# A change to a kernel

A Trainium2 kernel in Tile. Each change is traced through the code before it is run; then its result is given, and at the end why.

## The inputs

From the reference program:

~~~python
D_MODEL = 1024
BATCH = 1
SEQ = 2048
DEPTH = 1
DEC_BATCH = 1
DEC_SEQ = 32
PAST_LEN = 128
CHUNK = 64
WINDOW = 128
WINDOW_CHUNKS = WINDOW // CHUNK
N_HEADS = 8
N_KV_HEADS = 2
HEAD_DIM = 64
GROUP = N_HEADS // N_KV_HEADS
ATTN_DIM = N_HEADS * HEAD_DIM
KV_DIM = N_KV_HEADS * HEAD_DIM
CONV_DIM = 512
CONV_WIDTH = 3
PLE_DIM = 256
ROPE_THETA = 10000.0
EPS = 1e-6
NEG = -1e30
SPLIT_SIZES = (ATTN_DIM, KV_DIM, KV_DIM, ATTN_DIM, CONV_DIM, CONV_DIM, CONV_DIM, CONV_DIM, D_MODEL, D_MODEL)
IN_DIM = 2 * ATTN_DIM + 2 * KV_DIM + 4 * CONV_DIM + 2 * D_MODEL
kernel_name = "hybrid_swa_sink_shortconv_stream_step"
_drawn_inputs = setup_inputs
def setup_inputs(seed: int = 0) -> dict:
    key = jax.random.key(seed)
    ks = jax.random.split(key, 20)
    f32 = jnp.float32
    L = min(WINDOW, PAST_LEN)
    nrm = lambda k_, shape, s: jax.random.normal(k_, shape, f32) * s
    return {
        "x_prompt": nrm(ks[0], (BATCH, SEQ, D_MODEL), 1.0),
        "x_sample": nrm(ks[1], (DEC_BATCH, DEC_SEQ, D_MODEL), 1.0),
        "p_prompt": nrm(ks[2], (DEPTH, BATCH, SEQ, PLE_DIM), 1.0),
        "p_sample": nrm(ks[3], (DEPTH, DEC_BATCH, DEC_SEQ, PLE_DIM), 1.0),
        "cache_k": nrm(ks[4], (DEPTH, DEC_BATCH, L, N_KV_HEADS, HEAD_DIM), 1.0),
        "cache_v": nrm(ks[5], (DEPTH, DEC_BATCH, L, N_KV_HEADS, HEAD_DIM), 1.0),
        "state_conv": nrm(ks[6], (DEPTH, DEC_BATCH, CONV_WIDTH - 1, CONV_DIM), 1.0),
        "ln_g": 1.0 + nrm(ks[7], (DEPTH, D_MODEL), 0.05),
        "w_in": nrm(ks[8], (DEPTH, D_MODEL, IN_DIM), D_MODEL ** -0.5),
        "q_norm_g": 1.0 + nrm(ks[9], (DEPTH, HEAD_DIM), 0.05),
        "k_norm_g": 1.0 + nrm(ks[10], (DEPTH, HEAD_DIM), 0.05),
        "sink": nrm(ks[11], (DEPTH, N_HEADS), 0.5),
        "conv_w": nrm(ks[12], (DEPTH, CONV_WIDTH, CONV_DIM), CONV_WIDTH ** -0.5),
        "w_attn_out": nrm(ks[13], (DEPTH, ATTN_DIM, D_MODEL), ATTN_DIM ** -0.5),
        "w_conv_out": nrm(ks[14], (DEPTH, CONV_DIM, D_MODEL), CONV_DIM ** -0.5),
        "w_o": nrm(ks[15], (DEPTH, D_MODEL, D_MODEL), D_MODEL ** -0.5),
        "w_ple_gate": nrm(ks[16], (DEPTH, D_MODEL, D_MODEL), D_MODEL ** -0.5),
        "w_ple_proj": nrm(ks[17], (DEPTH, PLE_DIM, D_MODEL), PLE_DIM ** -0.5),
    }
def setup_inputs(seed=0):
    import zlib
    import numpy as np
    out = dict(_drawn_inputs(seed))
    spreads = {}
    factors = {'q_norm_g': 8.0, 'sink': 64.0}
    for name, (base, spread) in spreads.items():
        noise = np.random.default_rng([zlib.crc32(name.encode()), seed]).standard_normal(out[name].shape)
        drawn = base * np.exp(spread * noise) if base else spread * noise
        out[name] = __import__('jax').numpy.asarray(drawn.astype(out[name].dtype))
    for name, factor in factors.items():
        out[name] = (out[name] * factor).astype(out[name].dtype)
    return out
~~~

## The kernel

This version passes the check below. Parts that the changes do not touch are left out, as marked.

~~~python
from contextlib import ExitStack
import concourse.bass as bass
import concourse.tile as tile
from concourse import mybir
from concourse._compat import with_exitstack
F32 = mybir.dt.float32
F32R = mybir.dt.float32r
AF = mybir.ActivationFunctionType
ALU = mybir.AluOpType
AX = mybir.AxisListType
P = 128
D = 1024
TP = 2048
TS = 32
TT = TP + TS
KT = 8
HALVES = [(0, 512), (1024, 528)]
QM = 528
BLOCKS = [(0, 512), (512, 512), (1024, 528), (1552, 528)]
T3 = 1536
TILES = [(P * i, P) for i in range(12)] + [(T3, TS)] + [(T3 + TS + P * i, P) for i in range(4)]
W = 532
NV = 10
NC = 2 * P + 34
WB = 5
WARM = 5
AHEAD = 2
KP = 41
FIRST = 6
SECOND = 4
EPS = 1e-6
SCALE = 0.125
UQ, UGA, UC, UM, UY, UO, UPG, UPP = 0, 6, 10, 26, 42, 50, 58, 66
@with_exitstack
def tile_hybrid_stream_step(ctx: ExitStack, tc: tile.TileContext, x, xT, pT, wu, consts, rope, ckT, cv_dup,
                            ck_raw, cv_raw, yT, kpo, vpo, cpo, kso, vso, cso):
    nc = tc.nc
    add, sub, mul = ALU.add, ALU.subtract, ALU.mult
    const = ctx.enter_context(tc.tile_pool(name="const", bufs=1))
    wp = ctx.enter_context(tc.tile_pool(name="wp", bufs=WB))
    tp = ctx.enter_context(tc.tile_pool(name="tp", bufs=14))
    dram = ctx.enter_context(tc.tile_pool(name="dram", bufs=1, space=bass.MemoryType.DRAM))
    psp = ctx.enter_context(tc.tile_pool(name="psp", bufs=8, space=bass.MemoryType.PSUM))
# ... lines 44 to 46 left out
        return psp.tile([P, 512], F32, tag="ps", name=name)
    def tmp(name, dt=F32, cols=W):
        return tp.tile([P, cols], dt, tag="t", name=name)
    def scratch(name, cols=TT):
        return dram.tile([P, cols], F32, tag=name, name=name)
# ... lines 52 to 66 left out
    now, fin, seq, events = [0.0], [0.0], [0], []
    busy = {"V": 0.0, "S": 0.0, "G": 0.0, "Y": 0.0}
    live = {"ps": 0, "P": 0, "ph": 0, "qs": 0, "q": 0, "r": 0, "z": 0, "ga": 0, "tmp": 0, "wf": 0, "k": 0, "kx": 0, "v": 0}
    limit = {"ps": 8, "P": 2, "ph": 1, "qs": 1, "q": 1, "r": 1, "z": 1, "ga": 2, "tmp": 14, "wf": 8, "k": KP, "kx": 20, "v": NV // 2 - 1}
# ... lines 71 to 78 left out
    def cost(key, op, kw):
        if op == "dma_start":
            return 0.9 if kw.get("accum_op") is not None else 0.57 if key == "G" else 0.42
        n = size(kw["out"])
        if key == "T":
            return max(0.109, 0.00044 * n + 0.0064)
        if key == "S":
            return 0.2 + 0.00082 * n + (0.13 if kw.get("accum_out") is not None else 0.0)
        if key == "G":
            return 2.03 if kw.get("op") == ALU.pow else 0.35 + 0.0021 * n
# ... lines 89 to 91 left out
    class Engine:
        def __init__(self, key, engine):
            self.key, self.engine = key, engine
        def __getattr__(self, op):
            f = getattr(self.engine, op)
            def call(**kw):
                us = cost(self.key, op, kw)
                if self.key == "T":
                    now[0] += us
                    end = now[0]
                else:
                    busy[self.key] = end = max(busy[self.key], now[0]) + us
                if op == "dma_start":
                    if wire[0] is None:
                        end += 6.6 if kw.get("accum_op") is not None else 5.2
# ... lines 107 to 109 left out
                fin[0] = max(fin[0], end)
                return f(**kw)
            return call
    eV, eS, eG, eT, eY = [Engine(*x) for x in (("V", nc.vector), ("S", nc.scalar), ("G", nc.gpsimd), ("T", nc.tensor),
                                           ("Y", nc.sync))]
    def at(us, fn, need=None, rank=0):
        events.append((us, rank, seq[0], fn, need or {}))
# ... lines 117 to 120 left out
    def fits(need):
        return all(busy[n] <= now[0] + 0.35 if t == "@" else live[t] + n + (max(banks[0], floor[0]) if t == "ps" else 0) <= limit[t]
# ... lines 123 to 127 left out
    def go(g, us=None, need=None, rank=0):
        def step():
            fin[0] = now[0]
            try:
                need = next(g)
            except StopIteration:
                return
            if need is None:
                at(fin[0] - 0.1, step, None, rank)
            else:
                at(fin[0] + SEM, step, need, rank)
        at(now[0] if us is None else us, step, need, rank)
    def due():
        while True:
            for e in sorted((e for e in events if e[0] <= now[0]), key=order[0]):
                if fits(e[4]):
                    break
# ... lines 145 to 150 left out
    def idle(us=0.1):
        now[0] += us
        due()
    def restart():
        assert not events
        now[0], banks[0], wire[0] = 0.0, 0, None
        for x in (busy, live):
# ... lines 158 to 160 left out
    z_q = dram.tile([P, 6, TT], F32, tag="z_q", name="z_q")
    z_ga = dram.tile([P, 4, TT], F32, tag="z_ga", name="z_ga")
    z_at = dram.tile([P, 4, TT], F32, tag="z_at", name="z_at")
# ... lines 164 to 167 left out
    def split(hi, lo, src):
        nc.scalar.copy(out=hi, in_=src)
        nc.vector.tensor_tensor(out=lo, in0=src, in1=hi.bitcast(F32), op=sub)
    def split_half(hi, lo, src):
        nc.scalar.activation(out=hi, in_=src, func=AF.Copy, scale=0.5)
        nc.vector.scalar_tensor_tensor(out=lo, in0=src, scalar=0.5, in1=hi.bitcast(F32), op0=mul, op1=sub)
# ... lines 174 to 178 left out
    G = len(groups)
# ... lines 180 to 182 left out
    steps.append([(0, 0, 6)])
# ... lines 184 to 212 left out
    for i in range(G):
        steps += [[(0, i, 7)], [(0, i, 5)]]
        steps += [[(0, i + 1, 6)]] if i + 1 < G else [[seconds.pop(0)] for _ in range(2)]
        steps += [[(0, i, 3)], [(0, i, 4)]]
        while begun <= i + AHEAD and begun < G:
            steps += [[(0, begun, p)] for p in ((1,) if begun < FIRST + SECOND else (1, 2))]
            begun += 1
# ... lines 220 to 240 stand in the diff
    for s in steps:
        for s_ in s:
            key = ("s", *s_) if len(s_) == 3 else ("l", *s_[1:3], tile_of(s_[1], s_[3]))
            if key not in worder:
# ... lines 245 to 251 stand in the diff
    WS = {7: 0, 5: 1, 6: 2, 3: 3}
    raw_of, made, used = {}, [], [0]
    raws = [0]
    ahead, raws_ahead = [4], [2]
    def quad(name):
        return wp.tile([P, 4, P], F32, tag="wf", name=name, bufs=8)
    def load_quad(u, s, name):
        t = quad(name)
        nc.sync.dma_start(out=t, in_=wu[u, :, 4 * s:4 * s + 4, :])
        return t
    sums = {}
    def make_sums(g):
        _, _, u1, u2 = groups[g]
        a11, a21, a22, a12 = [load_quad(u, s, f"a{g}_{i}") for i, (u, s) in
                              enumerate(((u1, 0), (u2, 0), (u2, 1), (u1, 1)))]
        sc = quad(f"sc{g}")
        nc.vector.tensor_tensor(out=sc, in0=a11, in1=a21, op=add)
        nc.vector.tensor_tensor(out=a21, in0=a21, in1=a22, op=add)
        nc.vector.tensor_tensor(out=a11, in0=a11, in1=a21, op=add)
        nc.vector.tensor_tensor(out=a12, in0=a12, in1=a11, op=add)
# ... lines 272 to 288 stand in the diff
        if key[0] == "pp":
            return UPP + key[2] // 2, key[2] % 2
        if key[0] == "B" and key[4] not in WS:
            u = key[2] + key[3]
            return {1: (u, 0), 2: (u, 1), 4: (u + 4, 1)}[key[4]]
        return None
    def load_w(i):
        key = worder[i]
        if key[0] == "q":
            return load_quad(key[2], key[3], f"wr{i}")
        if key[0] == "pp":
# ... lines 300 to 302 left out
        _, h, g, p = key
        _, _, u1, u2 = groups[g]
        if p in (1, 2):
            return load_quad(u1, p - 1, f"wr{i}")
        if h == 0:
            if g not in sums:
                make_sums(g)
            return sums[g].pop(p)
# ... lines 311 to 313 left out
        nc.sync.dma_start(out=t, in_=wsum[g][:, WS[p]])
        return t
    quads_of = {}
    def load_second(g, p, name):
# ... lines 318 to 320 left out
        nc.sync.dma_start(out=t, in_=wsum[g][:, WS[3]])
        return t
    def load_set(gs, p, t, i):
# ... lines 324 to 326 left out
        elif len(gs) == 1:
            d[1] = quad(f"wr{i}")
            nc.gpsimd.tensor_tensor(out=d[1][:, 0:2], in0=d[0][:, 0::2], in1=d[0][:, 1::2], op=add)
        elif t == 1:
# ... lines 331 to 333 left out
            for o, v, w in ((d[1][:, 0:2], a[:, 0::2], b[:, 0::2]), (b[:, 0::2], b[:, 0::2], b[:, 1::2]),
                            (d[1][:, 2:4], a[:, 0::2], b[:, 0::2]), (d[3], a[:, 1::2], d[1][:, 2:4])):
                (nc.vector if p == 2 else nc.gpsimd).tensor_tensor(out=o, in0=v, in1=w, op=add)
            del d[0]
        return d[t] if t == 0 else d.pop(t)
    gone = [0]
    def prefetch(upto):
        upto = min(upto, len(worder))
        while len(made) < upto:
            i = len(made)
            while raws[0] < min(i + raws_ahead[0], len(worder)):
                raw_of[raws[0]] = load_w(raws[0])
                raws[0] += 1
            w = wp.tile([P, 2, 4, P], F32R, tag="w", name=f"w{i}")
            n = 2 if worder[i][0] == "l" and worder[i][3] == (3 if len(worder[i][1]) == 2 else 1) else 4
            split(w[:, 0, :n], w[:, 1, :n], raw_of.pop(i)[:, :n])
            made.append(w)
    def next_w(key):
        i = used[0]
        assert worder[i] == key, (worder[i], key)
        used[0] += 1
        prefetch(gone[0] + ahead[0])
        return made[i]
# ... lines 357 to 360 left out
    def row(name, dt=F32):
        return kp.tile([P, QM], dt, tag="k", name=name)
    def xrow(name, dt=F32):
        return xp.tile([P, QM], dt, tag="x", name=name)
    def pair(name, of=row):
        return of(f"{name}_h", F32R), of(f"{name}_l", F32R)
    def x_split(h, p, k, q, src):
        X[p, k] = pair(f"x{h}_{p}_{k}", xrow if p in (3, 4) or (p == 5 and (k >= 2 or h)) else row)
        split(X[p, k][0][:, :q], X[p, k][1][:, :q], src[:, :q])
    def rms_rows(name, q, mean):
        tiles = [(o, min(P, q - o)) for o in range(0, q, P)]
# ... lines 372 to 381 left out
        for i, (o, n) in enumerate(tiles):
            nc.tensor.transpose(out=rps[o // 512][:, o % 512:o % 512 + n], in_=dg[:n, i], identity=ident[:n, :n])
        nc.scalar.copy(out=rb[:, :min(q, 512)], in_=rps[0][:, :min(q, 512)])
        if q > 512:
            nc.scalar.copy(out=rb[:, 512:q], in_=rps[1][:, :q - 512])
        return rb
    def mean_of_tokens(name, t0):
        def mean(tiles, rs):
# ... lines 390 to 392 left out
            for i, (o, n) in enumerate(tiles):
# ... lines 394 to 397 left out
            nc.vector.scalar_tensor_tensor(out=rs[:, :m], in0=ms[:, 0, :m], scalar=EPS, in1=ms[:, 1, :m],
                                           op0=add, op1=add)
# ... lines 400 to 408 left out
    B, T = {}, {}
# ... lines 410 to 498 left out
    def consume(h, g, r, j, t, pss):
        kind, n, _, _ = groups[g]
# ... lines 501 to 597 left out
        ps = s.pop(b) if q in "BDC" else s[b]
# ... lines 599 to 629 left out
        elif groups[gs[0]][0] in ("Cu", "Bg"):
# ... lines 631 to 637 left out
    def run(todo):
# ... lines 639 to 645 left out
        for key in todo:
# ... lines 647 to 653 left out
        for (h, g, _), pss in zip(todo, banks):
# ... lines 655 to 657 left out
            def copy(name):
                t = tmp(f"{name}{h}_{g}")
                for ps, (c0, cn) in zip(pss, subs):
                    nc.scalar.copy(out=t[:, c0:c0 + cn], in_=ps[:, :cn])
                return t
# ... lines 663 to 715 left out
    def hilo0(h, lo, src, key, after=None):
        yield {"@": "S"}
        eS.copy(out=h, in_=src)
# ... lines 719 to 726 left out
        eY.dma_start(out=t[:, :512], in_=pT[k * P:(k + 1) * P, 512 * b:512 * b + 512])
# ... lines 728 to 732 left out
        eY.dma_start(out=raw, in_=wu[UPP + h // 2, :, 4 * (h % 2):4 * (h % 2) + 4, :])
# ... lines 734 to 737 left out
        eY.dma_start(out=cst, in_=consts)
# ... lines 739 to 742 left out
        eY.dma_start(out=v[:, :q0], in_=xT[k * P:(k + 1) * P, j * q0:(j + 1) * q0])
# ... lines 744 to 761 left out
        tiles = [(o, P) for o in range(0, q0, P)]
# ... lines 763 to 782 left out
        eS.copy(out=rb[:, :q0], in_=rps[:, :q0])
# ... lines 784 to 811 left out
        T[k] = xrow(f"T1_{k}")
# ... lines 813 to 831 left out
    def sums0():
# ... lines 833 to 837 left out
        sc = quad("sc0")
# ... lines 839 to 850 left out
        _, h, g, p = worder[i]
        t = quad(f"wr{i}")
        eY.dma_start(out=t, in_=wu[groups[g][2], :, 4 * (p - 1):4 * p, :])
# ... lines 854 to 864 left out
        eS.copy(out=w[:, 0], in_=src)
# ... lines 866 to 885 left out
    def wait0(keys, ps=0):
        n = 0
        while not all(k in have0 for k in keys) or live["ps"] + ps > 8:
# ... lines 889 to 895 left out
    def product0(bn):
        b, n = bn
        live["ps"] += 1
        ps = bank(f"pp{b}_{n}")
# ... lines 900 to 909 left out
        go(evict0(b, n, ps), now[0] + SEM, {"tmp": 1, "@": "S"}, -1)
    def evict0(b, n, ps):
        t = tmp(f"pp{b}_{n}")
# ... lines 913 to 918 left out
    def step0(todo):
        p = todo[0][2]
        pss = []
        for key in todo:
# ... lines 923 to 927 left out
            pss.append(s["b" if p == 2 else "a"][0])
        i0 = used[0]
        used[0] += len(todo)
        for k in range(4):
            wait0([(p, k)])
            x = X[p, k]
            for j, ps in enumerate(pss):
                wait0([("w", i0 + j)])
                w = made[i0 + j]
                for e, (a, r) in enumerate(((0, 0), (0, 1), (1, 0))):
# ... lines 938 to 940 left out
        for j, key in enumerate(todo):
            free("w")
            early = p == 2 and key[1] >= FIRST
            go(after0(key, pss[j]), now[0] + SEM,
               {"k" if early else "tmp": 1, "@": "S"} if early or p in (1, 6) else {"@": "V"}, -1)
    def after0(key, ps):
        h, g, p = key
        s = st[h, g]
        if p in (1, 6):
            t = s["s1" if p == 1 else "u2"] = tmp(f"s{p}_{g}")
            eS.copy(out=t[:, :q0], in_=ps[:, :q0])
            return
        if g >= FIRST:
            s["s2"] = row(f"s2_0_{g}")
            eS.copy(out=s["s2"][:, :q0], in_=ps[:, :q0])
# ... lines 956 to 959 left out
        t = s.pop("s1")
        eV.tensor_tensor(out=t[:, :q0], in0=ps[:, :q0], in1=t[:, :q0], op=add)
# ... lines 962 to 964 left out
        kind, n = groups[g][:2]
        if kind == "z":
            eG.dma_start(out=z_q[:, n, :q0], in_=t[:, :q0])
        elif kind == "ga":
# ... lines 969 to 972 left out
            eV.scalar_tensor_tensor(out=th[:, :q0], in0=th[:, :q0], scalar=1.0, in1=t[:, :q0], op0=add, op1=mul)
# ... lines 974 to 984 left out
    with tc.manual_schedule():
        warm = row("warm")
# ... lines 987 to 990 left out
        now[0] = 0.9
        free("k")
        due()
        while fill and fill[0][0][0] == 0:
            wait0(fill[0][1])
            if fill and fill[0][0][0] == 0:
                product0(fill.pop(0)[0])
        for todo in steps[:NS - 1]:
            step0(todo)
        while fill:
            wait0(fill[0][1])
            if fill:
                product0(fill.pop(0)[0])
        step0(steps[NS - 1])
        while events or todo_loads:
            idle()
            if not (set(live) - {"w", "tmp", "ps", "k"} and events) and not todo_loads and not events:
                break
    raws[0] = len(made)
    ahead[0] = WB
    gone[0] = used[0]
    at_step = {x: i for i, todo in enumerate(steps) for x in todo}
    refills = {}
    pairs_ = [gs for gs in sets if len(gs) == 2]
    for p, at_ in ((2, (0, G - 1, 2)), (1, (1, pairs_[1], 2, "E")), (6, (1, pairs_[3], 2, "E")), (7, (1, pairs_[5], 2, "E")),
                 (5, (1, pairs_[7], 2, "E")), (3, (1, pairs_[9], 2, "E")), (4, (1, sets[0][1], 6))):
# ... lines 1017 to 1023 stand in the diff
            continue
        if todo[0][:2] == (0, 0) and todo[0][2] in (3, 4):
            make_x(todo[0][2])
        run(todo)
        if todo[0] == (1, G - 1, 6):
            conv_rows(0)
# ... lines 1030 to 1034 left out
        if todo[0] in sums_at:
            quad_sums(*sums_at[todo[0]])
# ... lines 1037 to 1054 left out
    VH, VL = atile([P, NV, P], "VH"), atile([P, NV, P], "VL")
# ... lines 1056 to 1062 left out
    def sink_attention(name, ng, lhs, krhs, cn, e_out, norm, keys, sk, done, last, lag):
        GG = 2 * ng
        SS = []
        for kv in range(2):
# ... lines 1067 to 1071 left out
            SS.append(s)
        if last:
            free("qs")
        yield {}
        for kv in range(2):
            eS.copy(out=SS[kv][:, :ng, cn:cn + 1], in_=sk[:, kv * ng:(kv + 1) * ng].unsqueeze(2))
# ... lines 1078 to 1102 left out
        fin[0] += lag
# ... lines 1104 to 1106 left out
        for q0 in range(0, len(keys), 512 // w):
            qs = keys[q0:q0 + 512 // w]
            pp = bank(f"PT_{name}_{q0}")
            for i, (ins, kp_, vh, vl) in enumerate(qs):
                for j, src in enumerate(ins):
                    eT.transpose(out=pp[:kp_, i * w + j * P:i * w + (j + 1) * P], in_=src, identity=ident)
# ... lines 1113 to 1116 left out
            while i < len(qs):
                e = i
                while e < len(qs) and qs[e][1] == qs[i][1]:
                    e += 1
                n = qs[i][1]
                parts.append((ph[:n, i * w:e * w], pl[:n, i * w:e * w], pp[:n, i * w:e * w]))
                i = e
            pts += [(ph[:n, i * w:(i + 1) * w], pl[:n, i * w:(i + 1) * w], vh[:n], vl[:n])
                    for i, (_, n, vh, vl) in enumerate(qs)]
        yield {}
        free("P")
        for h, _, src in parts:
            eS.copy(out=h, in_=src)
        yield {}
        for x, (h, lo, src) in enumerate(parts):
            if x:
                yield None
            eV.tensor_tensor(out=lo, in0=src, in1=h.bitcast(F32), op=sub)
# ... lines 1135 to 1149 left out
    def attention(e):
# ... lines 1151 to 1160 left out
        eY.dma_start(out=zq[:, :, :n], in_=z_q[:, 0:4, cols])
        zkv = tmp(f"zkv{b}_{i}", cols=256).rearrange("p (j c) -> p j c", j=2)
        eY.dma_start(out=zkv[:, :, :n], in_=z_q[:, 4:6, cols])
        cs = sm.tile([P, 2, 64], F32, tag="cs", name=f"cs{b}_{i}")
        eY.dma_start(out=cs[:n], in_=rope[cols])
# ... lines 1166 to 1176 left out
        fin[0] = now[0]
# ... lines 1178 to 1187 left out
        fin[0] = max(fin[0], ab_done)
# ... lines 1189 to 1203 left out
        for h, _, src in vs:
# ... lines 1205 to 1217 left out
        for h, lo, src in vs:
            eV.tensor_tensor(out=lo, in0=src, in1=h.bitcast(F32), op=sub)
        fin[0] = busy["V"]
# ... lines 1221 to 1225 left out
        fin[0] = max(pow_done, busy["V"])
# ... lines 1227 to 1251 left out
        qs = sm.tile([P, nch, 2, 4, ch], F32R, tag="qs", name=f"qs{b}_{i}", bufs=1)
        src = pqt.rearrange("p (j a) -> p j a", j=4)[:, :, :n].rearrange("p j (c t) -> p c j t", c=nch)
        half = [(slice(64 * kv, 64 * kv + 64), slice(64 - 64 * kv, 128 - 64 * kv), kv) for kv in range(2)]
        eS.copy(out=kh, in_=pk2)
        for r, _, kv in half:
# ... lines 1257 to 1268 left out
        atile_ = sm.tile([P, 4, P], F32, tag="at", name=f"at{b}_{i}")
# ... lines 1270 to 1289 left out
        def chunk(c):
            m = 8 * b + 2 * i + c
            lo = max(0, 2 - m)
            w0 = (2 * i + c) * 64
            E = sm.tile([P, 2, 2, 194], F32, tag="E", name=f"E{m}")
            Pb = sm.tile([P, 2, 3, 2, 64], F32, tag="P", name=f"P{m}")
# ... lines 1296 to 1326 left out
        while b not in ac_open:
# ... lines 1328 to 1330 left out
    ac_open = {0, 1}
# ... lines 1332 to 1334 left out
    def hilo(scale, h, lo, src, nt, key, release=None):
        h, lo, src = h[:, :nt], lo[:, :nt], src[:, :nt]
# ... lines 1337 to 1357 left out
        eS.copy(out=KSH[:, :, 0:P], in_=kc)
# ... lines 1359 to 1367 left out
    def load_rows(u, name, src, b):
        t0, nt = blk(b)[:2]
        u[name] = (row if name == "tk" else tmp)(f"{name}{b}_{u['n']}")
        eY.dma_start(out=u[name][:, :nt], in_=src[:, t0:t0 + nt])
    units = []
    def unit(b, n, name, ws_, act, loads, done):
        units.append(dict(b=b, n=n, kind=name, name=f"{name}{b}_{n}", w=ws_, act=act, loads=loads, done=done, got=0))
    def put(dst, t, b, then=None):
        t0, nt = blk(b)[:2]
        eY.dma_start(out=dst[:, t0:t0 + nt], in_=t[:, :nt])
# ... lines 1378 to 1381 left out
    def done_yB(u, ps, c0, cn, end):
        tb, b = u["tb"], u["b"]
        eV.scalar_tensor_tensor(out=tb[:, c0:c0 + cn], in0=tb[:, c0:c0 + cn], scalar=1.0, in1=ps[:, :cn],
                               op0=add, op1=mul)
        yield {}
        banks[0] -= 1
        if end:
            go(put(z_t[1][u["n"]], tb, b, drop()))
    def done_pp(u, ps, c0, cn, end):
        eS.mul(out=u["pp"][:, c0:c0 + cn], in_=ps[:, :cn], mul=0.5)
        yield {}
        banks[0] -= 1
        if end:
            go(put(z_pp[u["n"]], u["pp"], u["b"], drop()))
    mT, rT = {}, {}
    F, XB = {}, {}
    def done_yA(u, ps, c0, cn, end):
        b, n, tk = u["b"], u["n"], u["tk"]
        t0, nt = blk(b)[:2]
        eV.scalar_tensor_tensor(out=tk[:, c0:c0 + cn], in0=tk[:, c0:c0 + cn], scalar=1.0, in1=ps[:, :cn],
                               op0=add, op1=mul)
# ... lines 1403 to 1406 left out
        if "tc" in u:
            eV.tensor_tensor(out=tk[:, :nt], in0=tk[:, :nt], in1=u["tc"][:, :nt], op=add)
        else:
            eG.dma_start(out=tk[:, :nt], in_=z_t[1][n][:, t0:t0 + nt], accum_op=add)
# ... lines 1411 to 1413 left out
        F[b // 2, UO, n // 4, b % 2, n % 4] = tk
    def big_x(s, x, scale):
        m = blk(2 * s)[1]
        def wait(ps, k):
            while not all(("XB", s, x, v, k) in have for v in ps):
# ... lines 1419 to 1421 left out
        for p in BO[x]:
            for k in range(4):
                q = [(s, x, i, j, k) for i, j in {1: [(0, 0)], 2: [(1, 0)], 6: [(1, 1), (0, 1)], 4: [(1, 0)]}.get(p, [])]
                while not all(v in F for v in q):
                    yield {}
                yield from wait({6: (1,), 5: (7, 6) if x == UPG else (7, 6, 2), 4: (2, 6)}.get(p, ()), k)
                b11, b12, b21, b22 = [F.get((s, x, i, j, k)) for i in range(2) for j in range(2)]
# ... lines 1429 to 1431 left out
                elif p == 6:
# ... lines 1433 to 1436 left out
                elif p == 7:
                    src = b12
                elif p == 5:
                    src, release = b12, lambda: free("k")
                    neg(src, b11, b22)
                    if x == UO:
                        neg(b21, b11, b21)
                    yield {}
                    if x == UO:
                        free("k")
                elif p == 3:
                    src, release = b22, lambda: free("k")
                elif x == UO:
# ... lines 1450 to 1457 left out
                go(hilo(scale, *XB[s, x, p, k], src, m, ("XB", s, x, p, k), release))
                yield {}
    big = {(s, x, n): {} for s in range(2) for x in (UO, UPG) for n in range(4)}
    def big_done(u, pss):
# ... lines 1462 to 1465 left out
        def copy(t):
            for ps, c0, cn in pss:
                eS.copy(out=t[:, c0:c0 + cn], in_=ps[:, :cn])
            return t
        def combine_(o, t, op):
            for ps, c0, cn in pss:
                eV.tensor_tensor(out=o[:, c0:c0 + cn], in0=t[:, c0:c0 + cn], in1=ps[:, :cn], op=op)
        def drop_banks():
            banks[0] -= len(pss)
        while not all(("e", s, x, n, v) in have for v in BIG_AFTER.get((x, p), ())):
            yield {}
        end = None
# ... lines 1478 to 1485 stand in the diff
            t, c12 = row(f"c21_{name}"), g["c12"]
            g["c21"] = t
            for ps, c0, cn in pss:
                eV.scalar_tensor_tensor(out=t[:, c0:c0 + cn], in0=ps[:, :cn], scalar=-1.0, in1=c12[:, c0:c0 + cn],
                                       op0=mul, op1=sub)
        elif p == 5:
            t = (row if x == UO else tmp)(f"c22_{name}")
            combine_(t, g["c21"], sub)
            end = 1, 1, t, "tmp"
        elif p == 3:
            combine_(g["c12"], g["c12"], add)
            end = 0, 1, g["c12"], "k"
        else:
            combine_(g["c21"], g["c21"], sub)
# ... lines 1500 to 1506 stand in the diff
    def big_end(u, i, j, t, tag):
        s, x, n = u["s"], u["x"], u["n"]
        k = n + 4 * i
        t0, m = blk(2 * s + j)[:2]
        t, cols = t[:, :m], slice(t0, t0 + m)
        if x == UO:
            eG.dma_start(out=t, in_=xT[k * P:(k + 1) * P, cols], accum_op=add)
            yield {}
            eY.dma_start(out=z_r[k][:, cols], in_=t)
            yield {}
            F[s, UPG, i, j, n] = t
# ... lines 1518 to 1520 left out
        while u["got"] > now[0]:
            yield {}
        eV.scalar_tensor_tensor(out=t, in0=t, scalar=1.0, in1=u["pp"][:, :m], op0=add, op1=mul)
        if "rs" in u:
            eV.tensor_tensor(out=t, in0=t, in1=u["rs"][:, :m], op=add)
        yield {}
        free("tmp", 1 + ("rs" in u))
        if "rs" not in u:
            eG.dma_start(out=t, in_=z_r[k][:, cols], accum_op=add)
            yield {}
# ... lines 1531 to 1537 stand in the diff
    def big_unit(s, x, n, p):
        i, j = {1: (0, 0), 2: (0, 0), 7: (1, 1), 5: (1, 1), 3: (0, 1), 6: (1, 0), 4: (1, 0)}[p]
        loads = []
        if x == UPG and p in (5, 3, 2, 4):
            loads = [("pp", z_pp[n + 4 * i])]
            if s and (n == 3 and p in (2, 4) or p == 4):
                loads.append(("rs", z_r[n + 4 * i]))
        units.append(dict(b=2 * s + j, n=n, p=p, x=x, s=s, kind="B", name=f"b{s}{x}_{n}_{p}", w=[("B", s, x, n, p)],
                          act=[()] * 4, loads=loads, got=0))
    def run_big(u):
        s, x, n, p = u["s"], u["x"], u["n"], u["p"]
# ... lines 1549 to 1555 stand in the diff
        if fresh:
            pss = []
            for e, (c0, cn) in enumerate(subs):
                while banks[0] + live["ps"] >= 8:
                    idle()
                banks[0] += 1
                pss.append((bank(f"b{s}{x}_{n}_{p}_{e}"), c0, cn))
# ... lines 1563 to 1568 left out
        for y, (ps, c0, cn) in enumerate(pss):
            for k in range(4):
                while ("XB", s, x, p, k) not in have or w_ready.get(wi, 1e9) > now[0]:
                    idle()
                hi, lo = [v[:, k] for v in W2[wi]]
                xh, xl = XB[s, x, p, k]
                for e, (w, r) in enumerate(((hi, xh), (hi, xl), (lo, xh))):
                    while begin and begin[0][0] <= work[0]:
                        begin.pop(0)[1]()
                    eT.matmul(out=ps[:, :cn], lhsT=w, rhs=r[:, c0:c0 + cn], start=fresh and k == 0 and e == 0,
# ... lines 1579 to 1581 left out
                if n == 3 and y == len(pss) - 1:
                    free("k", 2)
                    free("kx", 2)
        w_over(wk)
        go(big_done(u, pss), now[0] + SEM, BIG_NEED.get((x, p)), -1)
        floor[0] = 2
    def unit_of(kind, b, n):
# ... lines 1589 to 1595 stand in the diff
    for x in plan:
        if x[0] == "B":
            big_unit(*x[1:])
        else:
            unit_of(*x)
    def operand(key):
        return {"yc": lambda b, k: yc[b, k], "p": lambda b, k: prow[b][k], "ac": lambda b, k: acs[b][k]}[key[0]](*key[1:])
    prow = {}
    def split_rows(scale, pr, src, key, b):
        t0, nt = blk(b)[:2]
        t = tmp(f"{key[0]}f{key[1]}_{key[2]}")
        eY.dma_start(out=t[:, :nt], in_=src[:, t0:t0 + nt])
        yield {"k": 2}
        go(hilo(scale, *pr(), t, nt, key, drop()))
# ... lines 1610 to 1615 left out
    def load_p(b):
        for k in range(2):
            go(split_rows(1.0, lambda k=k: p_pair(b, k), pT[k * P:(k + 1) * P], ("p", b, k), b), now[0] + k,
               {"tmp": 1})
    def load_conv(b):
        for c in range(4):
            go(split_rows(0.5, lambda c=c: conv_pair(b, c), z_y[c], ("yc", b, c), b), now[0] + c, {"tmp": 1})
    for b in range(3):
        have.update({("yc", b, c): True for c in range(4)})
    widx = {}
# ... lines 1626 to 1633 stand in the diff
            assert worder[i] == key, (worder[i], key)
            used[0] += 1
            widx[key] = i
        return widx[key]
    def w_over(key):
        widx.pop(key)
        def give():
            room["w"] += 1
        at(now[0] + 0.5, give, None, -4)
    def split_w(i):
        room["w"] -= 1
        w = wp.tile([P, 2, 4, P], F32R, tag="w", name=f"w{i}")
        W2[i] = h, lo = w[:, 0], w[:, 1]
        src = raw_of.pop(i)
        eS.copy(out=h, in_=src)
        yield {}
        eV.tensor_tensor(out=lo, in0=src, in1=h.bitcast(F32), op=sub)
        yield {}
        w_ready[i] = now[0]
        room["wf"] += 1
    x_at, load_at = [0], [0]
    LEAD, LOOK = 2, 11
    def next_loads():
        while load_at[0] < min(x_at[0] + LEAD + 1, len(units)):
            u = units[load_at[0]]
            in_k = sum(name == "tk" for name, _ in u["loads"])
            if not fits({"tmp": len(u["loads"]) - in_k, "k": in_k}) or busy["Y"] > now[0] + 0.5:
                break
            for name, src in u["loads"]:
                take({"k" if name == "tk" else "tmp": 1})
                if src is None:
                    u[name] = tmp(f"{name}{u['b']}_{u['n']}")
                else:
                    fin[0] = 0.0
                    load_rows(u, name, src, u["b"])
                    u["got"] = max(u["got"], fin[0])
            u["loaded"] = True
# ... lines 1671 to 1694 stand in the diff
        due()
        for x, u in enumerate(units):
            x_at[0] = x
            b = u["b"]
            subs = blk(b)[2]
            n = len(u["act"])
            while not u.get("loaded"):
                idle()
            if u["kind"] == "B":
                run_big(u)
                continue
            for j, (c0, cn) in enumerate(subs):
                while banks[0] + live["ps"] >= 8:
# ... lines 1708 to 1710 left out
                for i, key in enumerate(u["act"]):
                    wk = u["w"][i // 4]
                    wi = w_of(wk, u)
                    while key not in have or w_ready.get(wi, 1e9) > now[0]:
                        idle()
                    k = i % 4 + (2 * (u["n"] % 2) if wk[0] == "pp" else 0)
                    hi, lo = [v[:, k] for v in W2[wi]]
                    a = operand(key)
                    for e, (w, r) in enumerate(((hi, a[0]), (hi, a[1]), (lo, a[0]))):
                        while begin and begin[0][0] <= work[0]:
                            begin.pop(0)[1]()
# ... lines 1722 to 1727 left out
                go(u["done"](u, ps, c0, cn, j == len(subs) - 1), max(now[0] + SEM, u["got"]), None, -1)
            kind = u["kind"]
            if kind == "pp":
                free("k", 4 if u["n"] == 7 else 0)
            elif u["n"] == (NA[b] if kind == "yA" else range(8))[-1]:
                free("k", 8)
        while events:
            idle(0.5)
    T, t = {}, 0.0
    for u in units:
        T[u["name"]] = t
# ... lines 1739 to 1745 stand in the diff
        begin.append((t, lambda e=e: go(attention(e), None, {"z": 1, "tmp": 2})))
# ... lines 1747 to 1753 stand in the diff
            yield from big_x(s, UPG, 1.0)
    begin.append((T["yA0_4"], lambda: go(big_rows())))
    begin.append((T[f"yA1_{NA[1][0]}"], lambda: go(load_cache(), None, {"tmp": 2})))
    begin.sort(key=lambda x: x[0])
    pump[0] = next_loads
    with tc.manual_schedule():
# ... lines 1760 to 1762 left out
def _units(w_in, w_a, w_b, w_o, w_pg, w_pp):
    import numpy as np
    def unit(w):
        return w.reshape(8, P, P).transpose(1, 0, 2)
    def heads(base):
        return [np.r_[base + 64 * j:base + 64 * j + 64, base + 64 * (4 + j):base + 64 * (4 + j) + 64] for j in range(4)]
    q0, k0, v0, ga0, b0, c0, u0, gc0, ma0, mb0 = 0, 512, 640, 768, 1280, 1792, 2304, 2816, 3328, 4352
    cols = heads(q0) + [np.r_[o:o + P] for o in (k0, v0)] + heads(ga0)
    for c in range(4):
        cols += [np.r_[o + c * P:o + (c + 1) * P] for o in (c0, u0, b0, gc0)]
    cols += [np.r_[o + n * P:o + (n + 1) * P] for o in (ma0, mb0) for n in range(8)]
    us = [unit(w_in[:, c]) for c in cols]
    wy = np.concatenate([w_a[np.concatenate(heads(0))], w_b], axis=0)
    for w in (wy, w_o, w_pg):
        us += [unit(w[:, n * P:(n + 1) * P]) for n in range(8)]
    pp = w_pp.reshape(2, P, 8, P).transpose(1, 2, 0, 3).reshape(P, 2, 8, P)
    us += [pp[:, 0], pp[:, 1]]
    return np.ascontiguousarray(np.stack(us))
def kernel(**inputs):
# ... lines 1782 to 1799 left out
    consts = np.concatenate([
        np.eye(P, dtype=f),
        np.broadcast_to(np.concatenate([a["q_norm_g"][0], a["k_norm_g"][0]])[None], (P, P)),
        a["ln_g"][0].reshape(KT, P).T,
        np.repeat(sink.reshape(4, 2).T, 64, axis=0),
        np.repeat(sink.reshape(2, 4).T, 32, axis=0),
# ... lines 1806 to 1808 left out
    arr = {
        "consts": consts,
        "x": xt,
        "xT": xt.T,
        "pT": pt.T,
        "wu": _units(a["w_in"][0], a["w_attn_out"][0], a["w_conv_out"][0], a["w_o"][0], a["w_ple_gate"][0], a["w_ple_proj"][0]),
# ... lines 1815 to 1823 left out
    for name, v in arr.items():
        v = np.ascontiguousarray(v)
        arrays["in_" + name] = v
        args[name] = nc.dram_tensor("in_" + name, v.shape, mybir.dt.from_np(v.dtype), kind="ExternalInput").ap()
    for name, s in outs.items():
        args[name] = nc.dram_tensor("out_" + name, s, F32, kind="ExternalOutput").ap()
# ... lines 1830 to 1833 left out
    y = np.ascontiguousarray(g["yT"].T)
# ... lines 1835 to 1839 left out
~~~

## The check

Each version is built for the chip and then run in the instruction-level simulator with its race detector on. The run must end, and the outputs must be finite and agree with the reference within bounds. A version can fail by a data race, a semaphore race, a deadlock, NaN or inf, wrong values, a read of memory that it has not written, or a refusal by the build. The simulator fills memory that was never written with NaN and refuses most reads of bytes that still belong to an earlier tile. Tile gives a tile its slot at its first write; tiles of one tag take their slots in the order in which the code first writes them, while other ready work may be reordered; a deadlock over slots is found when the kernel is built. The race detector takes semaphore waits and drains, with what follows from them, as order. Queue order serves between TensorE's matmuls and transposes, except in the row-tile case below; on another engine it does not order a compute instruction's write after an earlier compute instruction's read, whatever the distance. It also counts as data races, when nothing orders them, two engines on one PSUM bank and 32-partition quadrant, reads included; two matmuls from different row tiles of one tiling mode into one bank and quadrant; and two Pool instructions in which different Q7 cores both read or both write the same 16 partitions, the cores being counted from each operand's start partition. A wait on an engine's compute instruction covers its earlier compute instructions. Most reads of SBUF or PSUM bytes last written under another tensor's name are refused, padding included.

## Change 1, to the kernel above

~~~diff
--- before.py
+++ after.py
@@ -220,21 +220,25 @@
     steps += [[x] for x in seconds + rest]
     NB = len(BLOCKS)
     BO = {UO: (2, 1, 6, 7, 5, 3, 4), UPG: (1, 6, 7, 5, 3, 2, 4)}
-    NA = {0: (4, 5, 6, 7, 0, 1, 2, 3), 1: (0, 4, 1, 5, 2, 6, 3, 7), 2: (4, 5, 6, 7, 0, 1, 2, 3), 3: (4, 5, 6, 7, 0, 1, 2, 3)}
+    NA = [((4, 5, 6, 7, 0, 1, 2, 3), (0, 4, 1, 5, 2, 6, 3, 7))[b % 2] for b in range(NB)]
     def products_of(s_, x):
         def pairs_of(p, r):
             return [("B", s_, x, n, v) for e in (0, 2) for v in (p, r) for n in (e, e + 1)]
         out = {p: [("B", s_, x, n, p) for n in range(4)] for p in (2, 7, 4)}
-        out[1], out[5] = pairs_of(1, 6), pairs_of(5, 3)
+        out[5] = pairs_of(5, 3)
+        if x == UPG:
+            out[1] = pairs_of(1, 6)
+        else:
+            out.update({p: [("B", s_, x, n, p) for n in range(4)] for p in (1, 6)})
         return [v for p in BO[x] if p in out for v in out[p]]
     plan = [("yB", b, n) for n in range(2) for b in range(3)] + [("yB", 3, n) for n in range(2)]
     plan += [("yB", b, n) for n in range(2, 8) for b in range(4)]
     plan += [("pp", 2, n) for n in range(8)] + [("yA", 0, n) for n in NA[0]]
-    first = products_of(0, UO)
-    plan += first[:4] + [("pp", 3, n) for n in range(8)] + [("yA", 1, n) for n in NA[1]] + first[4:]
+    first, second = products_of(0, UO), products_of(1, UO)
+    plan += first[:8] + [("pp", 3, n) for n in range(8)] + [("yA", 1, n) for n in NA[1]] + first[8:]
     plan += products_of(0, UPG)
-    plan += [("yA", b, n) for n in NA[2] for b in (2, 3)]
-    plan += products_of(1, UO) + products_of(1, UPG)
+    plan += [("yA", 2, n) for n in NA[2]] + second[:8] + [("yA", 3, n) for n in NA[3]] + second[8:]
+    plan += products_of(1, UPG)
     def tile_of(gs, q):
         return "AB GF DE C".split().index(next(x for x in "AB GF DE C".split() if q in x)) if len(gs) == 2 else q == "C"
     worder = []
@@ -245,7 +249,7 @@
                 worder.append(key)
     for kind, b, n, *p in plan:
         key = {"B": (kind, b, n, *p), "yB": ("q", 0, UY + n, 1), "pp": ("pp", b, n // 2),
-               "yA": ("q", min(b, 2), UY + n, 0)}[kind]
+               "yA": ("q", b, UY + n, 0)}[kind]
         if key not in worder:
             worder.append(key)
     wsum = {g: dram.tile([P, 4, 4, P], F32, tag=f"ws{g}", name=f"ws{g}") for g in range(G)}
@@ -272,17 +276,20 @@
         sums[g] = {7: sc, 5: a21, 6: a11, 3: a12, 4: a22}
         for p, i in WS.items():
             nc.gpsimd.dma_start(out=wsum[g][:, i], in_=sums[g][p])
-    quad_sum = {(x, n): dram.tile([P, 4, 4, P], F32, tag=f"qs{x}_{n}", name=f"qs{x}_{n}") for x in (UO, UPG) for n in range(4)}
+    quad_sum = {(x, n): dram.tile([P, 4, 2, 4 * P], F32, tag=f"qs{x}_{n}", name=f"qs{x}_{n}") for x in (UO, UPG) for n in range(4)}
     def quad_sums(x, n):
         t = {}
         for name, u, e in (("a11", n, 0), ("a21", n + 4, 0), ("a22", n + 4, 1), ("a12", n, 1)):
-            t[name] = tmp(f"{name}_{x}_{n}")[:, :512].rearrange("p (a b) -> p a b", a=4)
-            nc.sync.dma_start(out=t[name], in_=wu[x + u, :, 4 * e:4 * e + 4, :])
-        t["sc"] = tmp(f"sc_{x}_{n}")[:, :512].rearrange("p (a b) -> p a b", a=4)
+            t[name] = tmp(f"{name}_{x}_{n}")[:, :512]
+            nc.sync.dma_start(out=t[name].rearrange("p (a b) -> p a b", a=4), in_=wu[x + u, :, 4 * e:4 * e + 4, :])
+        t["sc"] = tmp(f"sc_{x}_{n}")[:, :512]
         for o, v, w in (("sc", "a11", "a21"), ("a21", "a21", "a22"), ("a11", "a11", "a21"), ("a12", "a12", "a11")):
             nc.vector.tensor_tensor(out=t[o], in0=t[v], in1=t[w], op=add)
         for p, o in ((7, "sc"), (5, "a21"), (6, "a11"), (3, "a12")):
-            nc.gpsimd.dma_start(out=quad_sum[x, n][:, WS[p]], in_=t[o])
+            h, lo = tmp(f"qh{p}_{x}_{n}", F32R)[:, :512], t[o].bitcast(F32R)
+            split(h, lo, t[o])
+            nc.gpsimd.dma_start(out=quad_sum[x, n][:, WS[p], 0], in_=h.bitcast(F32))
+            nc.gpsimd.dma_start(out=quad_sum[x, n][:, WS[p], 1], in_=t[o])
     def raw_key(key):
         if key[0] == "q":
             return key[2:]
@@ -1017,7 +1024,7 @@
         refills[at_step[at_]] = p
     after = {at_step[1, pairs_[9], 2, "C"]: sets[0]}
     after.update({at_step[1, sets[i - 1][-1], 5]: sets[i] for i in range(1, len(sets))})
-    sums_at = {(0, 1 + 2 * n + e, 6): (x, n) for n in range(4) for e, x in enumerate((UO, UPG))}
+    sums_at = {(0, 3 + 2 * (n + 4 * e), 6): (x, n) for n in range(4) for e, x in enumerate((UO, UPG))}
     prep = [at_step[0, g, 7] for g in range(7, G)]
     for i, todo in enumerate(steps):
         if i < NS:
@@ -1478,8 +1485,12 @@
         if p == (2 if x == UO else 1):
             g["c11"] = copy((tmp if x == UO else row)(f"c11_{name}"))
         elif p in (1, 2):
+            if x == UO:
+                g["c12"] = copy(row(f"c12_{name}"))
             combine_(g["c11"], g["c11"], add)
             end = 0, 0, g["c11"], "k"
+        elif p == 6 and x == UO:
+            combine_(g["c12"], g["c12"], add)
         elif p == 6:
             g["c12"] = copy(row(f"c12_{name}"))
         elif p == 7:
@@ -1500,7 +1511,7 @@
             end = 1, 0, g["c21"], "k"
         yield {}
         have["e", s, x, n, p] = True
-        if p not in (1, 5):
+        if p != 5 and (p != 1 or x == UO):
             drop_banks()
         if end:
             go(big_end(u, *end), None, None, -1)
@@ -1531,7 +1542,7 @@
         eY.dma_start(out=yT[k * P:(k + 1) * P, cols], in_=t)
         yield {}
         free(tag)
-    BIG_NEED = {(UO, 2): {"tmp": 1}, (UO, 6): {"k": 1}, (UO, 7): {"k": 1}, (UO, 5): {"k": 1},
+    BIG_NEED = {(UO, 2): {"tmp": 1}, (UO, 1): {"k": 1}, (UO, 7): {"k": 1}, (UO, 5): {"k": 1},
                 (UPG, 1): {"k": 1}, (UPG, 6): {"k": 1}, (UPG, 7): {"k": 1}, (UPG, 5): {"tmp": 1}}
     BIG_AFTER = {(UO, 1): (2,), (UO, 6): (1,), (UO, 7): (6,), (UO, 5): (7,), (UO, 3): (5,), (UO, 4): (5,),
                  (UPG, 6): (1,), (UPG, 7): (6,), (UPG, 5): (7,), (UPG, 3): (5,), (UPG, 2): (1,), (UPG, 4): (5,)}
@@ -1549,7 +1560,7 @@
         g = big[s, x, n]
         subs = blk(2 * s)[2]
         floor[0] = 3 * len(subs)
-        fresh = p not in (6, 3)
+        fresh = p != 3 and (p != 6 or x == UO)
         if not fresh:
             while ("e", s, x, n, {6: 1, 3: 5}[p]) not in have:
                 idle()
@@ -1589,7 +1600,7 @@
         if kind == "yB":
             unit(b, n, "yB", [("q", 0, UY + n, 1)], [("yc", b, c) for c in range(4)], [("tb", z_t[1][n])], done_yB)
         elif kind == "yA":
-            unit(b, n, "yA", [("q", min(b, 2), UY + n, 0)], [("ac", b, j) for j in range(4)],
+            unit(b, n, "yA", [("q", b, UY + n, 0)], [("ac", b, j) for j in range(4)],
                  [("tk", z_t[0][n])] + ([("tc", z_t[1][n])] if n in NA[b][-2:] else []), done_yA)
         else:
             unit(b, n, "pp", [("pp", b, n // 2)], [("p", b, k) for k in range(2)], [("pp", None)], done_pp)
@@ -1626,8 +1637,8 @@
     W2 = {i: (made[i][:, 0], made[i][:, 1]) for i in range(used[0], len(made))}
     w_ready = {i: 0.5 for i in W2}
     room = {"w": WB - len(W2), "wf": 8}
-    n_load, to_split, landed = [raws[0]], list(range(len(made), raws[0])), {i: 3.0 for i in range(raws[0])}
-    room["wf"] -= len(to_split)
+    n_load, n_split, landed = [raws[0]], [len(made)], {i: 3.0 for i in range(raws[0])}
+    room["wf"] -= raws[0] - len(made)
     def w_of(key, u):
         if key not in widx:
             i = used[0]
@@ -1671,24 +1682,36 @@
             load_at[0] += 1
         while n_load[0] < min(len(worder), used[0] + LOOK) and busy["Y"] < now[0] + 0.5:
             i = n_load[0]
-            key = worder[i]
+            if not raw_key(worder[i]):
+                n_load[0] += 1
+                continue
             fin[0] = 0.0
             if room["wf"] < 1:
                 break
             room["wf"] -= 1
             t = quad(f"wr{i}")
-            if raw_key(key):
-                uu, e = raw_key(key)
-                eY.dma_start(out=t, in_=wu[uu, :, 4 * e:4 * e + 4, :])
-            else:
-                eY.dma_start(out=t, in_=quad_sum[key[2:4]][:, WS[key[4]]])
+            uu, e = raw_key(worder[i])
+            eY.dma_start(out=t, in_=wu[uu, :, 4 * e:4 * e + 4, :])
             raw_of[i] = t
             landed[i] = fin[0] + 0.5
-            to_split.append(i)
             n_load[0] += 1
-        if to_split and landed[to_split[0]] <= now[0] and room["w"] > 0 and busy["S"] < now[0] + (
-                0.3 if to_split[0] > used[0] + 2 else 1.5):
-            go(split_w(to_split.pop(0)))
+        while n_split[0] < len(worder) and room["w"] > 0:
+            i = n_split[0]
+            key = worder[i]
+            if raw_key(key):
+                if landed.get(i, 1e9) > now[0] or busy["S"] >= now[0] + (0.3 if i > used[0] + 2 else 1.5):
+                    break
+                go(split_w(i))
+            else:
+                if busy["Y"] >= now[0] + 0.5:
+                    break
+                room["w"] -= 1
+                w = wp.tile([P, 2, 4, P], F32R, tag="w", name=f"w{i}")
+                W2[i] = w[:, 0], w[:, 1]
+                fin[0] = 0.0
+                eY.dma_start(out=w.bitcast(F32).rearrange("p a b c -> p a (b c)"), in_=quad_sum[key[2:4]][:, WS[key[4]]])
+                w_ready[i] = fin[0] + 0.5
+            n_split[0] += 1
     work = [0.0]
     last_use = {k: x for x, u in enumerate(units) for k in u["w"]}
     def run_units():
@@ -1739,7 +1762,7 @@
         t += 3 * len(u["act"]) * sum(0.00044 * cn + 0.0064 for _, cn in blk(u["b"])[2])
     GAP = 7.0
     begin = []
-    e1, e2 = T[f"yA1_{NA[1][0]}"], T[f"b0{UPG}_0_2"]
+    e1, e2 = T[f"yA1_{NA[1][0]}"], T[f"yA2_{NA[2][0]}"]
     left.update({0: 4, 1: 4, 2: 5, 3: 5})
     for e in range(len(TILES)):
         t = 11 * e if e < 8 else e1 - 30 + (e2 - e1) * (e - 8) / 9
@@ -1747,7 +1770,8 @@
     begin.append((T["yB0_6"], lambda: load_p(2)))
     begin.append((T[f"yA0_{NA[0][4]}"], lambda: load_p(3)))
     begin.append((T["yB0_0"], lambda: load_conv(3)))
-    begin.append((T[f"b0{UPG}_0_2"], lambda: ac_open.update((2, 3))))
+    begin.append((T[f"b0{UPG}_0_2"], lambda: ac_open.add(2)))
+    begin.append((T[f"b1{UO}_0_2"], lambda: ac_open.add(3)))
     def big_rows():
         for s in range(2):
             yield from big_x(s, UO, 0.5)
~~~

### Trace

**Step 1. The diff, hunk by hunk.**
- `NA` becomes a list; `products_of` for `UO` emits p=2, then all p=1, then all p=6. The plan interleaves `second[:8]` with `yA` blocks 2 and 3.
- The `yA` weight key becomes `("q", b, UY + n, 0)` in `worder` and again in `unit_of`.
- `quad_sum` becomes DRAM `[P, 4, 2, 512]`, holding a high half and a low half. `quad_sums` uses four more tag-`t` tiles and in-place `lo`.
- `sums_at` moves to groups 3, 5, ..., 17.
- `big_done`, `BIG_NEED`, `fresh` and `drop_banks`: for `UO`, p=1 and p=6 no longer share PSUM banks; `c12` (tag `k`) is made at p=1.
- `to_split` becomes the counter `n_split`; the `wf` room is computed from counts.
- `next_loads`: raw loads skip sum keys. Splitting turns from a single `if` into a `while`; sum keys are loaded by DMA straight into a tag-`w` tile.
- The `e2` and `ac_open` times move.

**Step 2. Plan and keys.** `first[:8]` is p=2 for n=0..3, then p=1 for n=0..3, because `BO[UO]` begins (2, 1). p=6 follows after the `yA` units of block 1. `yA` has four distinct b, and `worder` and `unit_of` build the same tuple, so the assertion `worder[i] == key` still meets equal keys. `raw_key` for "q" returns `key[2:]`, which drops b: the same weight is simply loaded again.

**Step 3. `quad_sums`.** `split(h, lo, t[o])` writes `h` on ScalarE, then VectorE computes `t[o] - h` into `t[o]`'s own bytes, element on element. The overlap is exact, not shifted, so the Trainium skill's warning about partially overlapping operands does not reach it. The stored halves are `[P, 512]` each. The read is `quad_sum[...][:, WS[p]]`, `[P, 2, 512]`, into `w.bitcast(F32).rearrange("p a b c -> p a (b c)")`, also `[P, 2, 512]`. Both sides are F32, so no cast is asked of an SP DMA. Every sum used has p in (7, 5, 6, 3), the four written. At one time five `t` tiles must be live out of 14; how many the surrounding `run` holds is in lines left out.

**Step 4. `sums_at` range.** The last key is (0, 3+2·(3+4), 6) = (0, 17, 6). The 42 units below `UY` point to 21 groups if every group is a pair, and a step (0, i+1, 6) exists for i+1 < G. G is `len(groups)`, and `groups` is built in left-out lines, but `KP` and the other constants do not contradict it.

**Step 5. `UO` arithmetic.** Old: p=1's bank stayed and p=6 accumulated on it, giving c12 = P1 + P6. New: at p=1 `g["c12"] = copy(row(...))` holds P1, c11 + P1 goes out, and at p=6 `combine_(g["c12"], g["c12"], add)` gives P1 + P6. `fresh` is true for (UO, 6), so it opens new banks; `drop_banks` runs for (UO, 1). `BIG_NEED` moves one `k` from p=6 to p=1. `BIG_AFTER[(UO, 6)] = (1,)` orders the two. The values agree.

**Step 6. Start of the weight pump.** `made` reaches about `gone + 5`, so `room["w"] = WB - len(W2)` is a small number, 0 or 1. `n_split` starts at `len(made)`, and tiles between it and `raws[0]` are in `raw_of` with `landed` 3.0. The first trip matches the removed list.

**Step 7. The `while` in a later trip. Does each pass lower `room["w"]`?** For a raw key the body is `go(split_w(i))` then `n_split[0] += 1`. `split_w` is a generator; its first line, `room["w"] -= 1`, runs only at `next(g)`. `go` does not call `next`: it ends with `at(now[0] if us is None else us, step, need, rank)`, and `at` does `events.append(...)`. The step runs when `due` takes the event, after `next_loads` returns. So inside the loop neither `room["w"]` nor `busy["S"]` changes on raw keys. The old `if` started one split per call, which hid the delay. (The sum-key branch does decrement directly.)

**Step 8. With numbers.** The first worder entries here are `yB` weights n=0..7, then "pp" keys, all raw. Weight n=0 serves `yB` 0..2, then the three n=1 units, then block 3: seven units of twelve products per sub-block, each unit near 2.8 µs, about 20 µs. A load costs 0.42 µs on Y plus 5.2 µs, so by then the `wf` slots (8) hold landed quads, up to `used + LOOK`. `w_over` then gives room 1. The loop: i landed, `busy["S"]` low, event queued; room still 1; i+1 landed, queued; and so on until the first unlanded quad. Up to eight splits start against one free slot, and room falls to about -7.

**Step 9. Does that only slow the kernel?** Tag `w` has `bufs=WB` = 5. Each excess `eS.copy(out=h, ...)` is the first write of its tile and needs the slot of a weight whose last matmul is emitted later. `manual_schedule` keeps the emitted order, and ScalarE and VectorE queues are strict FIFO on the Trainium skill's PSUM page. The matching `eV.tensor_tensor(out=lo, ...)` are emitted about a microsecond apart, ahead of the later `done_yB` evictions, also on VectorE. The last excess copies need weights several n further on to be finished. Each n takes 1+1+2+2 = 6 banks, and there are 8, so TensorE runs out of banks waiting for evictions that stand behind a `lo` waiting for TensorE. That is a cycle.

**Step 10. What could save it.** Lines 117 to 120 and 145 to 150 are left out; `go` and the visible body of `at` already show the deferral. The condition on S could break the first pass only while S is busy, and then a later pump meets the same state.

**Step 11. Other places.** `ac_open.add` of 2 and then 3 precedes the first `yA` units of those blocks by the plan order. Whether the F32 DMA into an F32R tile suits a builder check is not stated by the Trainium skill.

**Step 12. Weighing.** The over-issued splits come in the first `yB` units, before any sum key is used, and recur whenever several quads have landed. The forecast is a deadlock over the `w` slots, found at build.

Verdict before the run: it deadlocks (chance of passing: 14 in 100).

### Result

The version deadlocked.

~~~text
DeadlockException: Deadlock detected!
Tile w364_10569 (needed by I-10570, InstTensorCopy from kernel.py::111) is waiting for a slot of tag 'w' of pool 'wp' (bufs=5); all of that tag's slots are held by w359_10181, w360_10197, w361_10267, w362_10565, w363_10567.
Tile yB3_2_1_10696 (needed by I-10697, InstMatmult from kernel.py::111) is waiting for a slot of tag 'ps' of pool 'psp' (bufs=8); all of that tag's slots are held by pkv0_2_10645, pq0_2_10640, pqt0_0_10497, yB0_2_0_10563, yB1_2_0_10605, yB2_2_0_10633, yB2_2_1_10660, yB3_2_0_10674.
If the tiles on a line above must be live at the same time, raise bufs= for their tag or give some of them another tag.
  line 1854, in kernel: with tile.TileContext(nc, schedule_with_timeline_sim=True) as tc:
~~~

## Trying a fix

Step 7 found this: `split_w` takes its room only when its event runs. The message shows w362, w363 and w364 begun together, the last with all five `w` slots held, while yB3_2_1 lacks a bank. Repair: charge `room["w"]` before `go`, inside the loop.

~~~diff
--- before.py
+++ after.py
@@ -1653,5 +1653,4 @@
         at(now[0] + 0.5, give, None, -4)
     def split_w(i):
-        room["w"] -= 1
         w = wp.tile([P, 2, 4, P], F32R, tag="w", name=f"w{i}")
         W2[i] = h, lo = w[:, 0], w[:, 1]
@@ -1702,4 +1701,5 @@
                 if landed.get(i, 1e9) > now[0] or busy["S"] >= now[0] + (0.3 if i > used[0] + 2 else 1.5):
                     break
+                room["w"] -= 1
                 go(split_w(i))
             else:
~~~

Each pass of the loop now lowers the count that its condition reads, for raw and sum keys alike, so no more weights are begun than `w_over` has given room for, and a first write waits only for matmuls already emitted. Two splits may still start together where two slots are free. Timing shifts could expose a shortage of `k` rows, since `c12` now lives from p=1 across block 1 of `yA`; that is the smaller risk. Chance of passing: 77 in 100.

The patched version passed the check.

The run confirms that, once each queued split is charged before `go`, the version builds, ends and agrees with the reference; the patched version was not run on a chip. The patch cures the fault for the check and keeps every hunk of the change. Two splits may still be queued in one call. No shortage of `k` rows showed; how near the count comes to `KP` was not measured, and no hunk was tested alone.

## Why change 1 failed

The rule is that a count which limits how many tiles are begun must be charged before control returns to the test that reads it. It follows from the printed code: `go` only queues the first step of a generator through `at`. The five slots of tag `w` come from `bufs=WB`, and the check states that tiles of one tag are first written in the order in which the code writes them. Before the change, the single `if` queued at most one split per call, so the queued step could run before the next call. The message names both waits: `w364` lacks a `w` slot and `yB3_2_1` lacks a bank. That the circle closes through VectorE, where the `lo` of `w364` stands before the evictions of `done_yB`, is inferred from the printed order of the code; the message does not list it.

On a chip. The build stops while the instructions are being ordered, so no program exists and nothing reaches a chip.

The trace in hindsight. The forecast was right. Step 7 decided it: the decrement sits in an unstarted generator.

Step 8, "against one free slot": the reported stop shows that two slots had been free, taken by w362 and w363. Its eight splits and -7 are not shown, since the message shows only three tiles made back to back, with ids two apart.

Step 9, "6 banks, and there are 8, so TensorE runs out": six fit in eight; three attention banks filled the rest. "need weights several n further on": w364 needs only one older slot.

Steps 3, 4, 6 and 10 leaned on left-out lines, and step 11 left the F32 DMA into the F32R tile open. The patched version keeps that DMA, the `quad_sums` tiles and the `sums_at` groups, so those doubts are settled for the check.

To carry over. When an `if` that starts one deferred job per call becomes a `while` guarded by a counter, check that the counter falls inside the loop and not in the generator's first step. Then count the tag's slots against the jobs queued in one call.
